# A change to a kernel

A Trainium2 kernel in Tile. Each change is traced through the code before it is run; then its result is given, and at the end why.

## The inputs

From the reference program:

~~~python
D_MODEL = 2048
BATCH = 1
SEQ = 256
DEPTH = 2
S5_WIDTH = D_MODEL
S5_GROUP = 16
S5_GROUPS = S5_WIDTH // S5_GROUP
S5_STATE = 64
S5_DT_MIN = 1e-3
S5_DT_MAX = 1e-1
ATT_HEADS = 16
ATT_HEAD_DIM = D_MODEL // ATT_HEADS
Q_LORA = 512
KV_LORA = 512
IDX_HEADS = 16
IDX_DIM = 128
IDX_TOPK = 256
Q_BLOCK = 128
DSA_IN_WIDTH = Q_LORA + KV_LORA + IDX_DIM + IDX_HEADS
REL_BUCKETS = 32
REL_MAX_DIST = 128
MOE_GROUPS = 4
MOE_PER_GROUP = 8
MOE_EXPERTS = MOE_GROUPS * MOE_PER_GROUP
MOE_TOPK = 2
MOE_FF = 256
DN_ALPHA = (2 * DEPTH) ** 0.25
DN_BETA = (8 * DEPTH) ** -0.25
N_S5_LAYERS = (DEPTH + 1) // 2
N_DSA_LAYERS = DEPTH // 2
LN_EPS = 1e-5
RMS_EPS = 1e-6
kernel_name = "hybrid_s5_dsa_hmoe_deepnorm"
~~~

The reference program's inputs, by name, type and shape:

~~~text
x: float32 [1, 256, 2048]
rel_bias: float32 [32, 16]
s5_w_in: float32 [1, 2048, 2048]
s5_a_re: float32 [1, 128, 64]
s5_a_im: float32 [1, 128, 64]
s5_log_dt: float32 [1, 128]
s5_b_re: float32 [1, 128, 64, 16]
s5_b_im: float32 [1, 128, 64, 16]
s5_c_re: float32 [1, 128, 16, 64]
s5_c_im: float32 [1, 128, 16, 64]
s5_d: float32 [1, 128, 16]
s5_w_glu: float32 [1, 2048, 2048]
s5_w_out: float32 [1, 2048, 2048]
dsa_w_in: float32 [1, 2048, 1168]
dsa_q_norm: float32 [1, 512]
dsa_kv_norm: float32 [1, 512]
dsa_w_uq: float32 [1, 512, 2048]
dsa_w_qidx: float32 [1, 512, 2048]
dsa_w_uk: float32 [1, 16, 128, 512]
dsa_w_uv: float32 [1, 16, 512, 128]
dsa_w_out: float32 [1, 2048, 2048]
moe_w_group: float32 [2, 2048, 4]
moe_b_group: float32 [2, 4]
moe_w_expert: float32 [2, 2048, 32]
moe_b_expert: float32 [2, 32]
moe_w_gate: float32 [2, 32, 2048, 256]
moe_w_up: float32 [2, 32, 2048, 256]
moe_w_down: float32 [2, 32, 256, 2048]
ln_mix_g: float32 [2, 2048]
ln_mix_b: float32 [2, 2048]
ln_ffn_g: float32 [2, 2048]
ln_ffn_b: float32 [2, 2048]
~~~

## The kernel

This version passes the check below. Parts that the changes do not touch are left out, as marked.

~~~python
import itertools
import math
from contextlib import ExitStack
import concourse.bass as bass
import concourse.tile as tile
from concourse import mybir
from concourse.bass import ds
from concourse._compat import with_exitstack
F32 = mybir.dt.float32
F32R = mybir.dt.float32r
BF16 = mybir.dt.bfloat16
I32 = mybir.dt.int32
AF = mybir.ActivationFunctionType
OP = mybir.AluOpType
AX = mybir.AxisListType
D = 2048
L = 256
P = 128
KC = D // P
CB = 512
NBLK = D // CB
GP = 16
NST = 64
NPAIR = 64
ALPHA = 4.0 ** 0.25
MAGIC = 1.5 * 2.0 ** 23
# ... lines 27 to 32 stand in the diff
TOPK = 64
NEXP = 32
CAP = 32
WCAP = 64
NQ = NEXP // 4
FF = 256
# ... lines 39 to 43 left out
def dram(ap, offset, dims):
    return bass.AP(tensor=ap.tensor, offset=ap.offset + offset, ap=dims)
@with_exitstack
def kernel_body(ctx: ExitStack, tc: tile.TileContext, A, out):
    nc = tc.nc
    V, S, G, T = nc.vector, nc.scalar, nc.gpsimd, nc.tensor
    const = ctx.enter_context(tc.tile_pool(name="const", bufs=1))
    ringp = ctx.enter_context(tc.tile_pool(name="ring", bufs=RING))
    accp = ctx.enter_context(tc.tile_pool(name="accp", bufs=1, reuse_waits="tile"))
    def mm(o, l, r, start, stop):
        T.matmul(o, l, r, start=start, stop=stop)
    def keep_warm(p, n):
        for _ in range(n):
            mm(p[:, 0:P], ident, ident, True, True)
# ... lines 58 to 61 left out
    def parts(src, dst):
        S.activation(dst[0], src, AF.Copy)
        V.tensor_tensor(dst[1], src, dst[0].bitcast(F32), op=OP.subtract)
# ... lines 65 to 72 left out
    def new_acc():
        accs.append(accp.tile([P, 2, D], F32, name="acc", tag="acc"))
    plan = []
    issued = []
    spare, spare_pool, last_spare = set(), [None], {}
    def issue():
        i = len(issued)
        if i < len(plan):
            t = (spare_pool[0] if i in spare else ringp).tile([P, 4096], F32, name="ring", tag="ring")
            plan[i](t)
            issued.append(t)
    taken = [0]
    def take():
        t = issued[taken[0]]
        taken[0] += 1
        return t
    def col_block(w, cols, rows_p, rows_c):
        def f(t):
            nc.sync.dma_start(t.rearrange("p (c n) -> p c n", c=KC),
                              dram(w, cols, [[rows_p, P], [rows_c, KC], [1, CB // 2]]))
        return f
    between = []
    def w_in_first(t):
        for k in range(2):
            nc.sync.dma_start(t.rearrange("p (c n) -> p c n", c=KC)[:, 8 * k:8 * k + 8],
                              dram(A["s5_w_in"], k * 8 * D, [[KC * D, P], [D, 8], [1, CB // 2]]))
            while between:
                between.pop(0)()
    def w_in_blk(b):
        return col_block(A["s5_w_in"], b * 256, KC * D, D)
    def w_glu_blk(b):
        return col_block(A["s5_w_glu"], b * 256, D, P * D)
    def out_blk(w, b, h):
        def f(t):
            nc.sync.dma_start(t.rearrange("p (c n) -> p c n", c=8),
                              dram(w, h * 8 * P * D + b * CB, [[D, P], [P * D, 8], [1, CB]]))
        return f
    def gb(g, b, i):
        def f(t):
            nc.sync.dma_start(t[:, 0:D], dram(A[g], i * D, [[0, P], [1, D]]))
            nc.sync.dma_start(t[:, D:2 * D], dram(A[b], i * D, [[0, P], [1, D]]))
        return f
# ... lines 115 to 125 stand in the diff
                plan.append(out_blk(A["s5_w_out"], b, h))
        plan.append(gb("ln_mix_g", "ln_mix_b", 0))
    accs = []
    class _Acc:
        def __getitem__(self, k):
            return accs[-1][k]
    acc = _Acc()
    ident = const.tile([P, P], F32, name="ident")
    def iota_diff(t):
        G.iota(t, pattern=[[1, P]], base=0, channel_multiplier=-1, allow_small_or_imprecise_dtypes=True)
    iota_diff(ident)
    V.tensor_scalar(ident, ident, 0.0, None, op0=OP.is_equal)
    def bucket_runs():
# ... lines 139 to 143 left out
        arr = [int(b[max(255 - i, 0)]) for i in range(384)]
        runs, st = [], 0
        for i in range(1, 385):
            if i == 384 or arr[i] != arr[st]:
                runs.append((st, i, arr[st]))
                st = i
        return runs
    lnp = ctx.enter_context(tc.tile_pool(name="lnp", bufs=1))
    drp = ctx.enter_context(tc.tile_pool(name="dad", bufs=1, space=bass.MemoryType.DRAM))
    scr = drp.tile([HEADS, P, 384], F32, name="scr")
    def bias_rows(relT, arr):
# ... lines 155 to 166 stand in the diff
            for c2 in range(2):
                for h in range(2):
                    T.transpose(p[:, c2 * 256 + h * 128:c2 * 256 + (h + 1) * 128], src[:, h, c + c2::KC], ident)
            S.activation(xT[:, c - c0:c - c0 + 2, :], p.rearrange("p (a b) -> p a b", a=2), AF.Copy)
    def s5():
        with ExitStack() as ph:
            big = ph.enter_context(tc.tile_pool(name="s5big", bufs=2, reuse_waits="tile"))
            late = ExitStack()
            prm = late.enter_context(tc.tile_pool(name="s5p", bufs=1, reuse_waits="tile"))
            prep, pbs = ExitStack(), ExitStack()
            keep = pbs.enter_context(tc.tile_pool(name="s5k", bufs=1, side="right", reuse_waits="tile"))
            ppb = pbs.enter_context(tc.tile_pool(name="s5pb", bufs=1, side="right", space=bass.MemoryType.PSUM, reuse_waits="tile"))
            tmp = prep.enter_context(tc.tile_pool(name="s5t", bufs=1, side="right", reuse_waits="tile"))
            pu = ph.enter_context(tc.tile_pool(name="s5u", bufs=1, space=bass.MemoryType.PSUM, reuse_waits="tile"))
            pro = prep.enter_context(tc.tile_pool(name="s5pro", bufs=3, space=bass.MemoryType.PSUM, reuse_waits="tile"))
            def small(name, shape):
                return tmp.tile(shape, F32, name=name)
            are = small("are", [64, 128]); aim = small("aim", [64, 128]); ldt = small("ldt", [64, 2])
            x = big.tile([P, 2, D], F32, name="x", tag="big")
            nc.sync.dma_start(ldt, dram(A["s5_log_dt"], 0, [[2, 64], [1, 2]]))
# ... lines 187 to 193 stand in the diff
                    nc.sync.dma_start(braw[i], dram(A[n], 0, [[P * GP, 64], [GP, P], [1, GP]]))
            between.append(load_b)
            issue()
            tbp = late.enter_context(tc.tile_pool(name="s5tb", bufs=2, reuse_waits="tile"))
            crp = late.enter_context(tc.tile_pool(name="s5c", bufs=3, reuse_waits="tile"))
            cr = {}
            def st_cr(cb, eng):
                cr[cb] = [crp.tile([P, NST], F32, name=f"cr{i}") for i in range(2)]
                for i, n in enumerate(("s5_c_re", "s5_c_im")):
                    eng.dma_start(cr[cb][i], dram(A[n], cb * P * NST, [[NST, P], [1, NST]]))
            for cb in range(3):
# ... lines 205 to 218 stand in the diff
                k = small(name + "k", [64, n]); f = small(name + "f", [64, n]); q = small(name + "q", [64, n])
                e = keep.tile([64, n], F32, name=name + "e"); s = small(name + "s", [64, n])
                si = tmp.tile([64, n], I32, name=name + "si")
                xc = small(name + "x", [64, n])
                fill = list(fill)
                def nxt():
# ... lines 225 to 230 left out
                V.tensor_scalar(k, k, MAGIC, None, op0=OP.subtract)
# ... lines 232 to 248 left out
                    nxt()
                return e, s
            v64 = lambda t: t.rearrange("p (a b) -> p a b", a=2)
            xr = small("xr", [64, 128]); th = small("th", [64, 128])
            phi = small("phi", [64, 128])
            t1 = small("t1", [64, 128]); t2 = small("t2", [64, 128]); fr = small("fr", [64, 128])
# ... lines 255 to 267 stand in the diff
                    S.activation(tb[cb][1][:, j, :], iot, AF.Identity, scale=PHI[:, pr:pr + 1], bias=cmag)
            def st_f(cb):
                V.scalar_tensor_tensor(fl(tb[cb][0]), fl(tb[cb][1]), MAGIC, fl(tb[cb][0]), op0=OP.subtract, op1=OP.subtract)
            keep_warm(pro.tile([P, 512], F32, name="mm"), W_S5[0])
            dt, _ = expm1_exp("dt", ldt, 2, [])
            V.tensor_scalar(are, are, -1e-4, None, op0=OP.min)
            dtb = dt[:, :, None].to_broadcast([64, 2, 64])
            V.tensor_tensor(v64(xr), v64(are), dtb, op=OP.mult)
            V.tensor_tensor(v64(th), v64(aim), dtb, op=OP.mult)
            def angle():
                V.tensor_tensor(fr, phi, t1, op=OP.subtract)
                S.activation(sn, fr, AF.Sin, scale=TWO_PI)
                S.activation(sh, fr, AF.Sin, scale=PI_LO)
            def to_phi():
# ... lines 282 to 288 stand in the diff
            pus = {}
            def st_u(cb, c0=0, c1=KC):
# ... lines 291 to 299 stand in the diff
                    mm(p[:, 0:L], w[:, c, (cb % 2) * 128:(cb % 2 + 1) * 128], xT[:, c, :], c == 0, c == KC - 1)
                if c1 < KC:
# ... lines 302 to 308 stand in the diff
                transpose_x(x, xT, pro, (2 * k,))
                if 2 <= k < 6:
                    st_u(0, 2 * (k - 2), 2 * (k - 1))
            r, em1 = expm1_exp("r", xr, 128, [
                lambda: V.tensor_scalar(phi, th, 1.0 / (2.0 * math.pi), None, op0=OP.mult),
                lambda: V.tensor_scalar(t1, phi, MAGIC, MAGIC, op0=OP.add, op1=OP.subtract),
                lambda: x_tr(0), lambda: x_tr(1), angle, to_phi, lambda: x_tr(2),
                lambda: V.tensor_tensor(den, are, are, op=OP.mult),
                lambda: V.tensor_tensor(t1, aim, aim, op=OP.mult),
                lambda: V.tensor_tensor(den, den, t1, op=OP.add),
                lambda: V.scalar_tensor_tensor(s2, sh, -2.0, sh, op0=OP.mult, op1=OP.mult)])
            zT = big.tile([P, KC, L], F32, name="zT", tag="big")
            pb = [ppb.tile([P, GP, 64], F32, name=f"pb{i}", bufs=1) for i in range(2)]
            def st_pb(i, g):
                for k in range(8 * g, 8 * g + 8):
                    T.transpose(pb[i][:, k, :], braw[i][:, :, k], ident[0:64, 0:64])
# ... lines 325 to 331 left out
            V.tensor_tensor(ni, r, sn, op=OP.mult)
            V.reciprocal(den, den)
            V.scalar_tensor_tensor(nr, s2, 1.0, em1, op0=OP.add, op1=OP.mult)
            V.tensor_tensor(t1, ni, aim, op=OP.mult)
            V.tensor_tensor(nr, nr, s2, op=OP.add)
            V.tensor_tensor(ki, ni, are, op=OP.mult)
            V.tensor_tensor(kr, nr, are, op=OP.mult)
            V.tensor_tensor(t2, nr, aim, op=OP.mult)
            V.tensor_tensor(kr, kr, t1, op=OP.add)
            V.tensor_tensor(ki, ki, t2, op=OP.subtract)
            V.tensor_tensor(kr, kr, den, op=OP.mult)
# ... lines 343 to 442 stand in the diff
                V.scalar_tensor_tensor(y, uT[cb], DD[:, cb:cb + 1], yp[:, 0:L], op0=OP.mult, op1=OP.add)
                S.activation(y2, y, AF.Square, scale=math.sqrt(0.044715))
            def st_g2(cb):
                y, y2, yp = yy[cb]
                V.scalar_tensor_tensor(y2, y2, 1.0, y, op0=OP.add, op1=OP.mult)
                S.activation(y2, y2, AF.Tanh, scale=SQ2PI)
            def st_g3(cb):
# ... lines 450 to 455 stand in the diff
                             start=(cb == 0 and ob % 2 == 0), stop=cb == KC - 1, skip_group_check=True)
            gx = []
            def st_x(c0, c1):
                if c0 == 0:
                    gx.extend((pu.tile([P, 2, L], F32, name="u"), take().rearrange("p (c n) -> p c n", c=KC)))
                for c in range(c0, c1):
# ... lines 462 to 524 stand in the diff
            st_glu(cb - 1, range(NG))
            st_y(cb); st_g1(cb); st_g2(cb); st_g3(cb)
            st_x(14, 15)
            st_glu(cb, range(NG))
            st_x(15, 16)
            for _ in range(NG // 2 + 1):
                issue()
            sT = [big.tile([P, KC, L], F32R, name="sTr", tag="big")]
            tgs = []
# ... lines 534 to 541 stand in the diff
                S.activation(tg, src, AF.Tanh, scale=0.25)
                V.scalar_tensor_tensor(tg, tg, 1.0, zT[:, ob, :], op0=OP.add, op1=OP.mult)
                tgs.append((ob, tg))
            late.close()
            wk = ph.enter_context(tc.tile_pool(name="s5w2", bufs=1, reuse_waits="tile"))
            spl = ph.enter_context(tc.tile_pool(name="s5sp", bufs=3, reuse_waits="tile"))
# ... lines 548 to 555 stand in the diff
                ws[i] = split(spl, ws["w"][:, (i % 8) * 512:(i % 8 + 1) * 512])
                if i % 8 == 7:
                    issue()
            w_split(0)
            todo = [lambda ob=ob: st_sig(ob, gl[ob // 2][:, ob % 2, :]) for ob in range(NG)]
            todo += [lambda ob=ob: st_sig(NG + ob, gx[0][:, ob, :]) for ob in range(2)]
            for c in range(0, KC, 4):
                parts(fl(zT[:, c:c + 4]), [fl(t[:, c:c + 4]) for t in (zr, zl)])
                if c == 0:
# ... lines 565 to 571 stand in the diff
                    for i, (a, b) in enumerate(((0, 0), (0, 1), (1, 0))):
                        for c2 in range(2):
                            for k in range(2):
                                n = c2 * 256 + k * 128
                                T.matmul(pg[:, k, :], ws[8 * o + c // 2][a][:, n:n + 128], (zr, zl)[b][:, c + c2, :],
                                         start=c + c2 + k + i == 0, stop=c + c2 == KC - 1 and i == 2, skip_group_check=True)
# ... lines 578 to 586 stand in the diff
            return out_proj(lambda c, h: [t[:, c, h * 128:(h + 1) * 128] for t in sT], po, spl, todo)()
    def out_proj(parts_of, pmm, spl, todo=()):
        stt = lnp.tile([P, 2, NBLK, 6], F32, name="ln_st")
        w, ws, po, rest, at = {}, {}, {}, list(todo), [0]
        N = 16 * NBLK
        def w_split(i):
            if i >= N:
                return
            if i % 8 == 0:
                w[0] = take().rearrange("p (c n) -> p c n", c=8)
# ... lines 597 to 599 left out
        def evac(b, h):
            bs = slice(b * CB, (b + 1) * CB)
            p = po[b][h]
            rest.append(lambda: V.scalar_tensor_tensor(acc[:, h, bs], acc[:, h, bs], ALPHA, p, op0=OP.mult, op1=OP.add))
            rest.append(lambda: V.bn_stats(stt[:, h, b, :], acc[:, h, bs]))
# ... lines 605 to 614 left out
                    po[b] = [pmm[b % 2].tile([P, 512], F32, name="mm") for _ in range(2)]
# ... lines 616 to 647 left out
    def ln_start(stt):
        if isinstance(stt, tuple):
            stt, gbt = stt
        else:
            gbt = take()
# ... lines 653 to 657 left out
        return mv, ve, gbt[:, 0:D], gbt[:, D:2 * D]
    def layer_norm(stt):
        mv, ve, g, b = ln_start(stt)
        cut = lambda t, q: t.rearrange("p (k c) -> p k c", c=KC)[:, :, 4 * q:4 * q + 4]
        def centre(q, h):
            V.scalar_tensor_tensor(cut(acc[:, h], q), cut(acc[:, h], q), mv[:, h, 0:1], cut(g, q), op0=OP.subtract, op1=OP.mult)
        rs = newton_rsqrt(ve, 2, [lambda q=q, h=h: centre(q, h) for q in range(2) for h in range(2)])
        def shift(q, h):
            V.scalar_tensor_tensor(cut(acc[:, h], q), cut(acc[:, h], q), rs[:, h:h + 1], cut(b, q), op0=OP.mult, op1=OP.add)
        return centre, shift, rs
    def last_norm(stt):
        with ExitStack() as ph:
            one = ph.enter_context(tc.tile_pool(name="fin", bufs=1, reuse_waits="tile"))
            ps = ph.enter_context(tc.tile_pool(name="finp", bufs=1, space=bass.MemoryType.PSUM, reuse_waits="tile"))
# ... lines 672 to 683 left out
            N = CB
            cs = [slice(c, c + N) for c in range(0, D, N)]
            row = ident[0:1, 0:1].to_broadcast([1, P])
            po = []
            for k, s in enumerate(cs):
                po.append(ps.tile([P, N], F32, name=f"po{k}"))
                mm(po[k], row, b[0:1, s], True, False)
            keep_warm(ps.tile([P, N], F32, name="junk"), W_END)
            def centre(h, s):
                V.scalar_tensor_tensor(acc[:, h, s], acc[:, h, s], mv[:, h, 0:1], g[:, s], op0=OP.subtract, op1=OP.mult)
            def store(h, s):
                nc.sync.dma_start(dram(out, h * P * D + s.start, [[D, P], [1, N]]), acc[:, h, s])
# ... lines 696 to 699 left out
            V.tensor_scalar(dg, ident, y[:, 1:2], None, op0=OP.mult)
            def shift(k):
                s = cs[k]
                V.scalar_tensor_tensor(acc[:, 0, s], acc[:, 0, s], y[:, 0:1], b[:, s], op0=OP.mult, op1=OP.add)
# ... lines 704 to 706 left out
            for k, s in enumerate(cs):
                if k > 1:
                    centre(1, s)
                mm(po[k], dg, acc[:, 1, s], False, True)
                S.activation(acc[:, 1, s], po[k], AF.Copy)
# ... lines 712 to 715 left out
    def gu_part(n, li, e, half):
        def f(t):
            for i in range(2):
                nc.sync.dma_start(t[:, i * D:(i + 1) * D],
                                  dram(A[n], (li * NEXP + e + i) * D * FF + half * 8 * FF, [[KC * FF, P], [1, 8 * FF]]))
        return f
    def dn_cols(li, e, half):
        def f(t):
            for j in range(2):
                nc.sync.dma_start(t[:, j * D:(j + 1) * D].rearrange("p (j n) -> p j n", j=2),
                                  dram(A["moe_w_down"], (li * NEXP + e + j) * FF * D + half * 1024,
                                       [[2 * D, P], [D, 2], [1, 1024]]))
        return f
    def dn_all(li, e):
        def f(t):
            nc.sync.dma_start(t, dram(A["moe_w_down"], (li * NEXP + e) * FF * D, [[2 * D, P], [1, 2 * D]]))
        return f
    def plan_moe(li):
        todo = []
        for qd in range(NQ):
            if qd == NQ - 1:
                at_gb = len(todo)
                todo.append(lambda t: None)
            for half in range(2):
                for n in ("moe_w_gate", "moe_w_up"):
                    for i in range(2):
                        todo.append(gu_part(n, li, 4 * qd + 2 * i, half))
            if qd < NQ - 1:
                for e in range(4):
                    todo.append(dn_all(li, 4 * qd + e))
            else:
                for half in range(2):
                    for i in range(2):
                        todo.append(dn_cols(li, 4 * qd + 2 * i, half))
        i = RING - 1
        while i < len(todo):
            spare.add(len(plan) + i)
            last_spare[li] = len(plan) + i
            i += RING + (i + RING < at_gb)
        plan.extend(todo)
    def moe(li, stt):
        with ExitStack() as ph:
            pool = lambda st, n, b, **k: st.enter_context(tc.tile_pool(name=n, bufs=b, reuse_waits="tile", **k))
            PS = dict(space=bass.MemoryType.PSUM)
# ... lines 760 to 763 left out
            prp = pool(pre, "mopre", 1, side="right")
# ... lines 765 to 773 left out
            G.dma_start(wge, dram(A["moe_w_group"], li * D * 4, [[KC * 4, P], [4, KC], [1, 4]]))
            G.dma_start(wex, dram(A["moe_w_expert"], li * D * NEXP, [[KC * NEXP, P], [NEXP, KC], [1, NEXP]]))
            bT = prp.tile([P, KC], F32, name="bT")
            G.dma_start(bT, dram(A["ln_mix_b"], li * D, [[KC, P], [1, KC]]))
            rbias = prp.tile([P, 36], F32, name="rbias")
            G.dma_start(rbias[:, 0:32], dram(A["moe_b_expert"], li * 32, [[0, P], [1, 32]]))
            G.dma_start(rbias[:, 32:36], dram(A["moe_b_group"], li * 4, [[0, P], [1, 4]]))
            S.activation(wr[:, :, 0:32], wex, AF.Copy)
            S.activation(wr[:, :, 32:36], wge, AF.Copy)
# ... lines 783 to 785 left out
            G.tensor_tensor(bw, wr, bT[:, :, None].to_broadcast([P, KC, 36]), op=OP.mult)
            gbr = sm("gbr", [8, 2, 256], F32R); gbl = sm("gbl", [8, 2, 256], F32R)
            id8 = sm("id8", [8, 8], F32R)
            for i, n in enumerate(("ln_ffn_g", "ln_ffn_b")):
                G.dma_start(gb8[:, i], dram(A[n], li * D, [[256, 8], [1, 256]]))
            slot1 = sm("slot1", [P, WCAP])
            G.iota(slot1, pattern=[[1, WCAP]], base=1, channel_multiplier=0, allow_small_or_imprecise_dtypes=True)
            slotp = sm("slotp", [P, 1])
            for j in range(4):
                G.iota(slotp[CAP * j:CAP * j + CAP], pattern=[[1, 1]], base=1, channel_multiplier=1,
                       allow_small_or_imprecise_dtypes=True)
            identb = sm("identb", [P, P], BF16)
            G.tensor_copy(identb, ident)
            trib = sm("trib", [P, P], BF16)
            G.memset(trib, 1.0)
            G.affine_select(trib, trib, pattern=[[1, P]], compare_op=OP.is_gt, fill=0.0, base=0, channel_multiplier=-1)
            oneb = sm("oneb", [P, P], BF16)
            G.memset(oneb, 1.0)
            gl = sm("gl", [P, 2, 16]); el = sm("el", [P, 2, 40])
            rp = sm("rp", [P, 2, 2, 8]); gr8 = sm("gr8", [P, 2, 8])
            for t in (gl, el, rp, gr8):
                G.memset(t, PAD)
            G.tensor_copy(id8, ident[0:8, 0:8])
            G.tensor_copy(gbr, gb8)
            G.tensor_tensor(gbl, gb8, gbr.bitcast(F32), op=OP.subtract)
            sbw = prp.tile([P, 36], F32, name="sbw")
            xT += [prp.tile([P, 4, L], F32, name=f"xT{i}") for i in range(1, 4)]
            xr = one.tile([P, 2, D], F32R, name="xr")
            xl = one.tile([P, 2, D], F32R, name="xl")
            pl = plg.tile([P, 2, 256], F32, name="pl")
            pjk = pool(pre, "mjk", 2, side="right", **PS)
# ... lines 817 to 825 left out
            keep_warm(pmm.tile([P, 512], F32, name="mm"), 8)
            centre, shift, rs = layer_norm(stt)
# ... lines 828 to 877 left out
            p = pmm.tile([P, 512], F32, name="mm")
# ... lines 879 to 887 left out
            pt = pl.rearrange("p a b -> p (a b)")
# ... lines 889 to 920 left out
            wk = pool(ph, "mow", 2)
# ... lines 922 to 930 left out
            def xs_tile():
                return wk.tile([P, KC, P], F32, name="xs")
            def gather(ohr, q, xs):
                p = pmm.tile([P, 512], F32, name="mm")
# ... lines 935 to 943 left out
                p = pmm.tile([P, 512], F32, name="mm")
# ... lines 945 to 954 left out
            def act_part(gu, g):
                sg = wk.tile([P, FF], F32, name="sg", bufs=1)
                S.activation(sg, gu[:, 0:FF], AF.Silu)
                hh = wk.tile([P, FF], F32, name="hh", bufs=1)
# ... lines 959 to 961 left out
                p = pmm.tile([P, 512], F32, name="mm")
# ... lines 963 to 969 left out
                    p = pmm.tile([P, 512], F32, name="mm")
# ... lines 971 to 989 left out
            def scatter(y, sc, b, h, first=False):
                ps = psc.tile([P, 512], F32, name="ps")
# ... lines 992 to 1008 left out
                p = pmm.tile([P, 512], F32, name="mm")
# ... lines 1010 to 1071 left out
                            p = pmm.tile([P, 512], F32, name="mm")
# ... lines 1073 to 1117 left out
            for qd in range(NQ):
# ... lines 1119 to 1133 left out
                hh = act_part(gu, gsl[qd])
# ... lines 1135 to 1176 left out
    def dsa(stt):
        att = 128.0 ** -0.5
        spans = ((0, 0, 128), (1, 128, 384))
        with ExitStack() as ph:
            pool = lambda st, n, b, **k: st.enter_context(tc.tile_pool(name=n, bufs=b, reuse_waits="tile", **k))
            PS = dict(space=bass.MemoryType.PSUM)
# ... lines 1183 to 1192 left out
            for h, a, b in spans:
                G.affine_select(cpen[:, a:b], cpen[:, a:b], pattern=[[-1, b - a]], compare_op=OP.is_ge, fill=NEG,
                                base=h * 128, channel_multiplier=1)
# ... lines 1196 to 1198 left out
            ki = one.tile([P, 2, 144], F32, name="ki")
            CUTS = (0, 390, 780, 1168)
            ps = ExitStack()
            ptr = pool(ph, "dtr", 2, **PS)
            pj = pool(ps, "dpj", 1, **PS)
            pp = [[pj.tile([P, 512], F32, name=f"pj{h}{i}") for h in range(2)] for i in range(3)]
# ... lines 1205 to 1275 left out
            wk = pool(ph, "daw", 2)
# ... lines 1277 to 1327 left out
            rs = st_rs(todo[2:])
# ... lines 1329 to 1335 left out
                p = pmm.tile([P, 512], F32, name="mm")
# ... lines 1337 to 1410 left out
                p2 = [(pmm, poo)[o % 2].tile([P, 512], F32, name="mm") for _ in range(2)]
# ... lines 1412 to 1426 left out
            hk, uk, sc, pe, pt, sms, wu = {}, {}, {}, {}, {}, {}, {}
# ... lines 1428 to 1450 left out
                p = pmm.tile([P, 512], F32, name="mm")
# ... lines 1452 to 1475 left out
            def st_pt(hd):
                p = poo.tile([P, 512], F32, name="mm")
                for i in range(3):
                    T.transpose(p[:, i * 128:(i + 1) * 128], pe[hd][:, i * 128:(i + 1) * 128], ident)
                pt[hd] = wk.tile([P, 384], F32, name="pT")
                V.tensor_copy(pt[hd], p[:, 0:384])
            def st_o(hd):
                po = poo.tile([P, 512], F32, name="mm")
# ... lines 1484 to 1538 left out
def kernel(**inputs):
# ... lines 1540 to 1551 left out
    for i, (shape, dtype) in enumerate(_OUTS):
        dt = _mybir.dt.from_np(_np.dtype(dtype))
        outs.append(nc.dram_tensor(f"out_{i}_dram", shape, dt, kind="ExternalOutput").ap())
# ... lines 1555 to 1559 left out
~~~

## The check

Each version is built for the chip and then run in the instruction-level simulator with its race detector on. The run must end, and the outputs must be finite and agree with the reference within bounds. A version can fail by a data race, a semaphore race, a deadlock, NaN or inf, wrong values, a read of memory that it has not written, or a refusal by the build. The simulator fills memory that was never written with NaN and refuses most reads of bytes that still belong to an earlier tile. Tile gives a tile its slot at its first write; tiles of one tag take their slots in the order in which the code first writes them, while other ready work may be reordered; a deadlock over slots is found when the kernel is built.

## Change 1, to the kernel above

~~~diff
--- before.py
+++ after.py
@@ -27,6 +27,7 @@
 TWO_PI = 6.2831850051879883
 PI_LO = TWO_PI / 2
 SQ2PI = math.sqrt(2.0 / math.pi)
+C2 = L // 2
 LN_EPS = 1e-5
 RMS_EPS = 1e-6
 HEADS = 16
@@ -115,11 +116,12 @@
     def plan_s5():
         plan.append(w_in_first)
         plan.append(w_in_blk(1))
-        for b in range(4):
+        plan.append(w_in_blk(2))
+        for b in range(2):
             plan.append(w_glu_blk(b))
+        for b in range(3, 8):
+            plan.append(w_in_blk(b))
         for b in range(2, 8):
-            plan.append(w_in_blk(b))
-        for b in range(4, 8):
             plan.append(w_glu_blk(b))
         for b in range(4):
             for h in range(2):
@@ -155,12 +157,13 @@
         G.dma_start(relT, dram(A["rel_bias"], 0, [[1, HEADS], [HEADS, 32]]))
         for s0, s1, b in bucket_runs():
             G.tensor_copy(arr[:, s0:s1], relT[:, b:b + 1].to_broadcast([HEADS, s1 - s0]))
-        G.dma_start(scr, arr[:, None, :].to_broadcast([HEADS, P, 384]))
-    def load_x(dst, between=None):
+    def bias_out(arr, k):
+        G.dma_start(scr[:, 32 * k:32 * k + 32], arr[:, None, :].to_broadcast([HEADS, 32, 384]))
+    def load_x(dst, between=None, apart=P * D, step=D):
         for h in range(2):
             if h and between:
                 between()
-            nc.sync.dma_start(dst[:, h], dram(A["x"], h * P * D, [[D, P], [1, D]]))
+            nc.sync.dma_start(dst[:, h], dram(A["x"], h * apart, [[step, P], [1, D]]))
     def transpose_x(src, xT, pool, cs, c0=0):
         for c in cs:
             p = pool.tile([P, 512], F32, name="mm")
@@ -187,7 +190,7 @@
             def small_loads():
                 nc.sync.dma_start(are, dram(A["s5_a_re"], 0, [[128, 64], [1, 128]]))
                 nc.sync.dma_start(aim, dram(A["s5_a_im"], 0, [[128, 64], [1, 128]]))
-            load_x(x, small_loads)
+            load_x(x, small_loads, D, 2 * D)
             braw = [small(f"braw{i}", [64, P, GP]) for i in range(2)]
             def load_b():
                 for i, n in enumerate(("s5_b_re", "s5_b_im")):
@@ -205,14 +208,22 @@
                 st_cr(cb, nc.sync)
             for _ in range(RING - 1):
                 issue()
-            iot = prm.tile([P, L], F32, name="iot")
-            G.iota(iot, pattern=[[1, L]], base=0, channel_multiplier=0, allow_small_or_imprecise_dtypes=True)
+            iot = prm.tile([P, C2], F32, name="iot")
+            G.iota(iot, pattern=[[2, C2]], base=0, channel_multiplier=0, allow_small_or_imprecise_dtypes=True)
             cmag = prm.tile([P, 1], F32, name="cmag"); V.memset(cmag, MAGIC)
             chpi = prm.tile([P, 1], F32, name="chpi"); V.memset(chpi, math.pi / 2)
             par = prm.tile([P, 2], F32, name="par")
             V.tensor_reduce(par[:, 0:1], ident.rearrange("p (a b c) -> p a b c", a=4, b=2)[:, :, 0, :],
                             axis=AX.XY, op=OP.add)
             V.tensor_scalar(par[:, 1:2], par[:, 0:1], -1.0, 1.0, op0=OP.mult, op1=OP.add)
+            pr2 = prm.tile([P, 2], F32, name="pr2")
+            V.tensor_reduce(pr2[:, 0:1], ident.rearrange("p (a b c) -> p a b c", a=2, b=2)[:, :, 0, :],
+                            axis=AX.XY, op=OP.add)
+            V.tensor_scalar(pr2[:, 1:2], pr2[:, 0:1], -1.0, 1.0, op0=OP.mult, op1=OP.add)
+            bd = prm.tile([P, P], F32, name="bd")
+            bdr = prm.tile([P, 8], F32, name="bdr")
+            V.tensor_reduce(bdr, ident.rearrange("p (a b) -> p a b", a=8), axis=AX.X, op=OP.add)
+            G.tensor_copy(bd.rearrange("p (a b) -> p a b", a=8), bdr[:, :, None].to_broadcast([P, 8, 16]))
             warm = small("warm", [1, 1])
             S.activation(warm, cmag[0:1], AF.Silu)
             def expm1_exp(name, x, n, fill):
@@ -255,13 +266,13 @@
             sn = small("sn", [64, 128]); sh = small("sh", [64, 128])
             s2 = small("s2", [64, 128]); nr = small("nr", [64, 128]); ni = small("ni", [64, 128])
             den = small("den", [64, 128]); kr = keep.tile([64, 128], F32, name="kr"); ki = keep.tile([64, 128], F32, name="ki")
-            pp = prm.tile([P, 5, 64], F32, name="pp")
-            RR, PHI, KR, KI, DD = (pp[:, i, :] for i in range(5))
+            pp = prm.tile([P, 10, 64], F32, name="pp")
+            RR, PHI, KR, KI, AI, AR, NAI, KR2, KI2, DD = (pp[:, i, :] for i in range(10))
             tb = {}
             fl = lambda t: t.rearrange("p a b -> p (a b)")
             def st_km(cb, j0=0, j1=4):
                 if j0 == 0:
-                    tb[cb] = [tbp.tile([P, 4, L], F32, name=n) for n in ("ang", "kk")]
+                    tb[cb] = [tbp.tile([P, 4, C2], F32, name=n) for n in ("ang", "kk")]
                 for j in range(j0, j1):
                     pr = 4 * cb + j
                     S.activation(tb[cb][0][:, j, :], iot, AF.Copy, scale=PHI[:, pr:pr + 1])
@@ -282,7 +293,7 @@
                 pt = pro.tile([P, 512], F32, name="mm")
                 T.transpose(pt[:, 64:128], phi, ident[0:64, 0:64])
                 V.tensor_copy(PHI, pt[:, 64:128])
-            NG = 8
+            NG = 4
             gl = []
             win, wgl = {}, {}
             uT, bt, ct, ec, gg = {}, {}, {}, {}, {}
@@ -291,9 +302,6 @@
                 if c0 == 0:
                     if cb % 2 == 0:
                         win[cb // 2] = take().rearrange("p (c n) -> p c n", c=KC)
-                        if cb == 2:
-                            for i in range(NG // 2):
-                                wgl[i] = take().rearrange("p (c n) -> p c n", c=KC)
                     pus[cb] = pu.tile([P, 512], F32, name="u")
                 w, p = win[cb // 2], pus[cb]
                 for c in range(c0, c1):
@@ -302,7 +310,7 @@
                     return
                 if cb % 2 == 1:
                     issue()
-                uT[cb] = wk.tile([P, L], F32, name="uT", bufs=3)
+                uT[cb] = wk.tile([P, L], F32, name="uT", bufs=4)
                 S.activation(uT[cb], p[:, 0:L], AF.Copy)
             xT = big.tile([P, KC, L], F32, name="xT", tag="big")
             def x_tr(k):
@@ -343,100 +351,139 @@
             V.tensor_tensor(ki, ki, den, op=OP.mult)
             st_f(0)
             pt = pro.tile([P, 512], F32, name="mm")
-            for i, q in ((0, r), (2, kr), (3, ki)):
+            for i, q in enumerate((r, kr, ki, ni, nr)):
                 T.transpose(pt[:, i * 64:(i + 1) * 64], q, ident[0:64, 0:64])
-            V.tensor_copy(pp[:, 0, :], pt[:, 0:64])
-            V.tensor_copy(pp[:, 2:4, :], pt[:, 128:256].rearrange("p (a b) -> p a b", a=2))
-            E = accp.tile([P, 2, 64, 2, GP], F32, name="E", tag="acc")
-            G.memset(E[:, :, 0:16], 0.0)
-            G.memset(E[:, :, 16:64], 0.0)
+            V.tensor_copy(pp[:, 2:5, :], pt[:, 64:256].rearrange("p (a b) -> p a b", a=3))
+            V.tensor_scalar(AR, pt[:, 256:320], 1.0, None, op0=OP.add)
+            S.activation(RR, pt[:, 0:64], AF.Square)
+            S.activation(NAI, pt[:, 192:256], AF.Copy, scale=-1.0)
+            E = accp.tile([P, 2, 2, 64, GP], F32, name="E", tag="acc")
             prep.close()
             wk = late.enter_context(tc.tile_pool(name="s5w", bufs=2, reuse_waits="tile"))
-            d16 = wk.tile([16, 128], F32, name="d16", tag="y", bufs=1)
+            w1 = wk.tile([P, 64], F32, name="w1", tag="y", bufs=1)
+            w2 = wk.tile([P, 64], F32, name="w2", tag="y2", bufs=1)
+            V.tensor_tensor(KR2, KR, AR, op=OP.mult)
+            V.tensor_tensor(w1, KI, NAI, op=OP.mult)
+            V.tensor_tensor(KI2, KR, AI, op=OP.mult)
+            V.tensor_tensor(w2, KI, AR, op=OP.mult)
+            V.tensor_tensor(KR2, KR2, w1, op=OP.add)
+            V.tensor_tensor(KI2, KI2, w2, op=OP.add)
+            d16 = wk.tile([16, 128], F32, name="d16", bufs=1)
             G.dma_start(d16, dram(A["s5_d"], 0, [[128, 16], [1, 128]]))
             def make_E(q, n=1):
                 sl, w = slice(16 * q, 16 * (q + n)), 16 * n
-                mt = [wk.tile([P, 4, L], F32, name=f"p{i}", tag=f"p{i}", bufs=1).rearrange("p a b -> p (a b)")[:, 0:GP * w].rearrange(
+                mt = [wk.tile([P, 4, C2], F32, name=f"p{i}", tag=f"p{i}", bufs=1).rearrange("p a b -> p (a b)")[:, 0:GP * w].rearrange(
                     "p (b c) -> p b c", b=GP) for i in range(4)]
-                krb = KR[:, None, sl].to_broadcast([P, GP, w])
-                kib = KI[:, None, sl].to_broadcast([P, GP, w])
-                for i, (k, c) in enumerate(((0, krb), (1, kib), (0, kib), (1, krb))):
-                    V.tensor_tensor(mt[i], pb[k][:, :, sl], c, op=OP.mult)
-                for hh in range(2):
-                    ps = slice(64 * hh, 64 * hh + 64)
-                    vv = [m[ps].rearrange("p a b -> p b a") for m in mt]
-                    V.tensor_tensor(E[ps, 0, sl, hh, :], vv[0], vv[1], op=OP.subtract)
-                    V.tensor_tensor(E[ps, 1, sl, hh, :], vv[2], vv[3], op=OP.add)
-            bias_rows(wk.tile([HEADS, 32], F32, name="relT", tag="y2", bufs=1),
-                      wk.tile([HEADS, 384], F32, name="arr", tag="ct", bufs=3))
+                for s, (k0, k1) in enumerate(((KR2, KI2), (KR, KI))):
+                    krb = k0[:, None, sl].to_broadcast([P, GP, w])
+                    kib = k1[:, None, sl].to_broadcast([P, GP, w])
+                    for i, (k, c) in enumerate(((0, krb), (1, kib), (0, kib), (1, krb))):
+                        V.tensor_tensor(mt[i], pb[k][:, :, sl], c, op=OP.mult)
+                    vv = [m.rearrange("p a b -> p b a") for m in mt]
+                    V.tensor_tensor(E[:, s, 0, sl, :], vv[0], vv[1], op=OP.subtract)
+                    V.tensor_tensor(E[:, s, 1, sl, :], vv[2], vv[3], op=OP.add)
+            arr = wk.tile([HEADS, 384], F32, name="arr", bufs=1)
+            bias_rows(wk.tile([HEADS, 32], F32, name="relT", bufs=1), arr)
             ps, gs_ = ExitStack(), ExitStack()
             pbx = ps.enter_context(tc.tile_pool(name="s5bx", bufs=1, space=bass.MemoryType.PSUM, reuse_waits="tile"))
-            py = pu2 = ps.enter_context(tc.tile_pool(name="s5y", bufs=1, space=bass.MemoryType.PSUM, reuse_waits="tile"))
+            py = ps.enter_context(tc.tile_pool(name="s5y", bufs=1, space=bass.MemoryType.PSUM, reuse_waits="tile"))
             def st_ec(cb):
                 ec[cb] = [wk.tile([P, 2, NST], F32, name=f"ec{i}") for i in range(2)]
                 for i in range(2):
                     for j in range(2):
                         S.activation(ec[cb][i][:, j, :], cr[cb][i], AF.Copy, scale=par[:, j:j + 1])
-            def st_tr(cb, p=None):
-                if p is None:
-                    p = pu.tile([P, 512], F32, name="u")
+            ebs = [prm.tile([P, 4, 4, 2, GP], F32, name=f"eb{i}") for i in range(3)]
+            for t in ebs:
+                G.memset(t, 0.0)
+            def st_eb(cb):
+                for hh in range(2):
+                    h = slice(64 * hh, 64 * hh + 64)
+                    G.tensor_copy(ebs[cb % 3][h, :, :, hh, :], E[h, :, :, 4 * cb:4 * cb + 4].rearrange("p s i q k -> p (s i) q k"))
+            def both(cb, s, i):
+                return ebs[cb % 3][:, 2 * s + i].rearrange("p q h k -> p (q h k)")
+            ptc, k0 = {}, {}
+            def st_tr(cb):
+                p = ptr.tile([P, 512], F32, name="te")
+                for s in range(2):
+                    for i in range(2):
+                        n = (2 * s + i) * 128
+                        T.transpose(p[:, n:n + 128], both(cb, s, i), ident)
+                pc = ptc[cb] = ptr.tile([P, 512], F32, name="tc")
                 for i in range(2):
-                    T.transpose(p[:, i * 128:(i + 1) * 128],
-                                E[:, i, 4 * cb:4 * cb + 4].rearrange("p a b c -> p (a b c)"), ident)
-                    T.transpose(p[:, 256 + i * 128:256 + (i + 1) * 128], ec[cb][i].rearrange("p a b -> p (a b)"), ident)
-                bt[cb] = wk.tile([P, 2, P], F32, name="bt")
-                S.activation(bt[cb], p[:, 0:256].rearrange("p (a b) -> p a b", a=2), AF.Copy)
-                ct[cb] = wk.tile([P, 3, P], F32, name="ct", bufs=3)
-                S.activation(ct[cb][:, 0, :], p[:, 256:384], AF.Copy)
-                S.activation(ct[cb][:, 1:3, :], p[:, 256:512].rearrange("p (a b) -> p a b", a=2), AF.Copy, scale=-1.0)
+                    T.transpose(pc[:, i * 128:(i + 1) * 128], ec[cb][i].rearrange("p a b -> p (a b)"), ident)
+                ct[cb] = wk.tile([P, 2, 2, P], F32, name="ct", bufs=4)
+                S.activation(ct[cb][:, 1, 0, :], pc[:, 0:128], AF.Copy)
+                S.activation(ct[cb][:, 1, 1, :], pc[:, 128:256], AF.Copy, scale=-1.0)
+                bt[cb] = wk.tile([P, 2, 2, 2, P], F32, name="bt", bufs=1)
+                for q in range(2):
+                    S.activation(bt[cb][:, q].rearrange("p a b c -> p (a b c)"), p, AF.Copy, scale=pr2[:, q:q + 1])
+            def st_k0(cb):
+                for i in range(2):
+                    mm(ptc[cb][:, 256:384], both(cb, 1, i), ct[cb][:, 1, i, :], i == 0, i == 1)
+            def st_ca(cb):
+                t = wk.tile([P, 2, P], F32, name="ca", bufs=1).rearrange("p a (q k) -> p a q k", q=4)
+                c = [ct[cb][:, 1, i, :].rearrange("p (q k) -> p q k", q=4)[:, None].to_broadcast([P, 2, 4, 32]) for i in range(2)]
+                o = ct[cb][:, 0].rearrange("p a (q k) -> p a q k", q=4)
+                f = [pp[:, j:j + 2, 4 * cb:4 * cb + 4][:, :, :, None].to_broadcast([P, 2, 4, 32]) for j in (5, 4)]
+                V.tensor_tensor(o, c[0], f[0], op=OP.mult)
+                V.tensor_tensor(t, c[1], f[1], op=OP.mult)
+                V.tensor_tensor(o, o, t, op=OP.add)
+            def st_k0e(cb):
+                k0[cb] = wk.tile([P, P], F32, name="k0", bufs=3)
+                V.tensor_tensor(k0[cb], ptc[cb][:, 256:384], bd, op=OP.mult)
             def st_sc(cb):
                 ang, kk = map(fl, tb[cb])
                 S.activation(kk, ang, AF.Abs)
                 S.activation(ang, ang, AF.Sin, scale=-TWO_PI)
                 S.activation(kk, kk, AF.Sin, scale=-TWO_PI, bias=chpi)
             bx = {}
-            def st_bu(cb, b2):
-                bx[cb, b2] = pbx.tile([P, 2, 2, L], F32, name="bx")
-                for i in range(2):
-                    for j in range(2):
-                        q = 2 * b2 + j
-                        rs = slice(32 * q, 32 * q + 32)
-                        mm(bx[cb, b2][:, j, i, :], bt[cb][rs, i, :], uT[cb][rs, :], True, True)
-            def st_in(cb, b2):
-                if b2 == 0:
-                    gg[cb] = [wk.tile([P, 4, L], F32, name=n, bufs=1) for n in ("gr", "gi")]
-                t = [wk.tile([P, 2, L], F32, name=n, bufs=1) for n in ("t1", "t2")]
-                sl = slice(2 * b2, 2 * b2 + 2)
-                st, ctb = (tb[cb][i][:, sl, :] for i in range(2))
-                gr, gi = (gg[cb][i][:, sl, :] for i in range(2))
-                br, bi = bx[cb, b2][:, :, 0, :], bx[cb, b2][:, :, 1, :]
+            def st_bu(cb):
+                p = bx[cb] = pbx.tile([P, 4, 2, C2], F32, name="bx")
+                for q in range(2):
+                    for i in range(2):
+                        for s in range(2):
+                            for h in range(2):
+                                rs = slice(64 * h, 64 * h + 64)
+                                mm(p[:, 2 * h + q, i, :], bt[cb][rs, q, s, i, :], uT[cb][rs, s * C2:(s + 1) * C2],
+                                   s == 0, s == 1)
+            def st_in(cb):
+                gg[cb] = [wk.tile([P, 4, C2], F32, name=n, bufs=1) for n in ("gr", "gi")]
+                t = [wk.tile([P, 4, C2], F32, name=n, bufs=1) for n in ("t1", "t2")]
+                st, ctb = tb[cb]
+                gr, gi = gg[cb]
+                br, bi = bx[cb][:, :, 0, :], bx[cb][:, :, 1, :]
                 V.tensor_tensor(gr, br, ctb, op=OP.mult)
                 V.tensor_tensor(t[0], bi, st, op=OP.mult)
                 V.tensor_tensor(t[1], br, st, op=OP.mult)
                 V.tensor_tensor(gi, bi, ctb, op=OP.mult)
                 V.tensor_tensor(fl(gr), fl(gr), fl(t[0]), op=OP.add)
                 V.tensor_tensor(fl(gi), fl(gi), fl(t[1]), op=OP.subtract)
-            def st_scan(cb, b2):
-                for j in range(2 * b2, 2 * b2 + 2):
+            def st_scan(cb):
+                for j in range(4):
                     pr = 4 * cb + j
-                    rb = RR[:, pr:pr + 1].to_broadcast([P, L])
+                    rb = RR[:, pr:pr + 1].to_broadcast([P, C2])
                     for g in gg[cb]:
                         V.tensor_tensor_scan(g[:, j, :], rb, g[:, j, :], 0.0, op0=OP.mult, op1=OP.add)
             prods = {}
             def st_p(cb):
                 st, ctb = map(fl, tb[cb])
                 gr, gi = map(fl, gg[cb])
-                p = [wk.tile([P, 4, L], F32, name=f"p{i}", tag=f"p{i}", bufs=1) for i in range(4)]
-                for i, (a, b) in enumerate(((gr, ctb), (gi, st), (gr, st), (gi, ctb))):
-                    V.tensor_tensor(fl(p[i]), a, b, op=OP.mult)
+                p = [wk.tile([P, 4, C2], F32, name=f"p{i}", tag=f"p{i}", bufs=1) for i in range(4)]
+                V.tensor_tensor(fl(p[0]), gr, ctb, op=OP.mult)
+                V.scalar_tensor_tensor(fl(p[1]), gi, -1.0, st, op0=OP.mult, op1=OP.mult)
+                V.tensor_tensor(fl(p[2]), gr, st, op=OP.mult)
+                V.tensor_tensor(fl(p[3]), gi, ctb, op=OP.mult)
                 prods[cb] = p
             yy = {}
             def st_y(cb):
                 yp = py.tile([P, 512], F32, name="yp")
-                for i, ci in enumerate((0, 1, 2, 2)):
-                    for q in range(4):
-                        mm(yp[32 * q:32 * q + 32, 0:L], ct[cb][:, ci, 32 * q:32 * q + 32], prods[cb][i][:, q, :],
-                           i == 0, i == 3)
+                T.matmul(yp[:, 0:C2], k0[cb], uT[cb][:, 0:C2], start=True, stop=False, skip_group_check=True)
+                for i in range(4):
+                    for s in range(2):
+                        for q in range(4):
+                            o, m = yp[32 * q:32 * q + 32], prods[cb][i][:, q, :]
+                            T.matmul(o[:, C2:L] if s else o[:, 1:C2], ct[cb][:, s, i // 2, 32 * q:32 * q + 32],
+                                     m if s else m[:, 0:C2 - 1], start=False, stop=i == 3, skip_group_check=True)
                 yy[cb] = [wk.tile([P, L], F32, name="y", tag="y", bufs=1), wk.tile([P, L], F32, name="y2", bufs=1), yp]
             def st_g1(cb):
                 y, y2, yp = yy[cb]
@@ -450,6 +497,9 @@
                 y, y2, yp = yy[cb]
                 V.scalar_tensor_tensor(zT[:, cb, :], y2, 1.0, y, op0=OP.add, op1=OP.mult)
             def st_glu(cb, obs):
+                if not wgl:
+                    for i in range(NG // 2):
+                        wgl[i] = take().rearrange("p (c n) -> p c n", c=KC)
                 for ob in obs:
                     w = wgl[ob // 2]
                     T.matmul(gl[ob // 2][:, ob % 2, :], w[:, cb, (ob % 2) * 128:(ob % 2 + 1) * 128], zT[:, cb, :],
@@ -462,63 +512,76 @@
                     for k in range(2):
                         T.matmul(gx[0][:, k, :], gx[1][:, c, k * 128:(k + 1) * 128], zT[:, c, :],
                                  start=c + k == 0, stop=c == KC - 1, skip_group_check=True)
-            make_E(0)
+            make_E(0, 2)
+            st_eb(0)
             st_ec(0)
             st_sc(0)
             st_u(0, 8, KC)
-            make_E(1)
-            pt = py.tile([P, 512], F32, name="yp")
-            st_tr(0, pt)
-            st_bu(0, 0)
+            st_u(1)
             pt = py.tile([P, 512], F32, name="yp")
             T.transpose(pt[:, 0:16], d16, ident[0:16, 0:16])
             V.tensor_copy(DD[:, 0:16], pt[:, 0:16])
+            st_eb(1)
+            st_eb(2)
+            make_E(2, 2)
+            pbs.close()
+            ptr = gs_.enter_context(tc.tile_pool(name="s5tr", bufs=1, side="right", space=bass.MemoryType.PSUM, reuse_waits="tile"))
+            pgl = gs_.enter_context(tc.tile_pool(name="s5g", bufs=1, side="right", space=bass.MemoryType.PSUM, reuse_waits="tile"))
+            gl += [pgl.tile([P, 2, L], F32, name=f"gl{i}") for i in range(NG // 2)]
+            st_tr(0)
             st_km(1)
-            st_ec(1); st_u(1, 0, 8)
+            st_ec(1)
+            st_u(2, 0, 8)
+            st_bu(0)
+            st_k0(0)
+            st_ca(0)
+            st_k0e(0)
+            st_tr(1)
+            st_u(2, 8, KC)
             for cb in range(KC):
                 nx = cb + 2
-                st_in(cb, 0)
+                st_in(cb)
                 if cb:
                     st_y(cb - 1)
+                if cb + 1 < KC:
+                    st_k0(cb + 1)
                 if cb > 1:
-                    st_glu(cb - 2, range(0, NG // 2))
-                st_bu(cb, 1)
-                if cb == 0:
-                    st_u(1, 8, KC); st_tr(1)
+                    st_glu(cb - 2, range(NG))
+                elif cb + 1 < KC:
+                    st_u(cb + 3, 0, 8)
+                if cb + 1 < KC:
+                    st_bu(cb + 1)
                 if cb:
                     st_g1(cb - 1)
                 if cb + 1 < KC:
-                    st_f(cb + 1); st_sc(cb + 1)
-                st_scan(cb, 0)
+                    st_f(cb + 1)
+                    st_sc(cb + 1)
+                st_scan(cb)
                 if cb:
                     st_g2(cb - 1)
+                if cb + 1 < KC:
+                    st_ca(cb + 1)
+                    st_k0e(cb + 1)
                 if nx < KC:
                     st_ec(nx)
-                    st_u(nx)
-                else:
-                    st_x(*((0, 9) if nx == KC else (9, 14)))
-                st_in(cb, 1)
+                    if nx + 1 < KC and cb > 1:
+                        st_u(nx + 1, 0, 8)
+                    st_tr(nx)
+                    if nx + 1 < KC:
+                        st_u(nx + 1, 8, KC)
+                if nx + 1 >= KC:
+                    st_x(*((0, 6), (6, 12), (12, 14))[nx + 1 - KC])
                 if cb:
                     st_g3(cb - 1)
-                if cb + 1 < KC:
-                    st_bu(cb + 1, 0)
-                if nx < KC:
-                    st_tr(nx)
                 if nx + 1 < KC:
                     st_cr(nx + 1, G)
+                    st_eb(nx + 1)
                 if nx == KC:
                     new_acc()
                     load_x(accs[-1])
-                st_scan(cb, 1)
-                if cb == 0:
-                    make_E(2, 2)
+                if 4 <= cb < 8:
+                    bias_out(arr, cb - 4)
                 st_p(cb)
-                if cb == 1:
-                    pbs.close()
-                    pgl = gs_.enter_context(tc.tile_pool(name="s5g", bufs=1, side="right", space=bass.MemoryType.PSUM, reuse_waits="tile"))
-                    gl += [pgl.tile([P, 2, L], F32, name=f"gl{i}") for i in range(NG // 2)]
-                if cb > 1:
-                    st_glu(cb - 2, range(NG // 2, NG))
                 if nx < KC:
                     st_km(nx)
             cb = KC - 1
@@ -534,8 +597,10 @@
             def st_sig(ob, src):
                 if tgs:
                     o1, t1 = tgs.pop()
-                    S.activation(sT[0][:, o1], t1, AF.Copy, scale=0.25)
-                    V.scalar_tensor_tensor(sT[1][:, o1], t1, 0.25, sT[0][:, o1].bitcast(F32), op0=OP.mult, op1=OP.subtract)
+                    t1 = t1.rearrange("p (s c) -> p s c", s=2)
+                    o = [t[:, o1].rearrange("p (c s) -> p s c", s=2) for t in sT]
+                    S.activation(o[0], t1, AF.Copy, scale=0.25)
+                    V.scalar_tensor_tensor(o[1], t1, 0.25, o[0].bitcast(F32), op0=OP.mult, op1=OP.subtract)
                 if src is None:
                     return
                 tg = wk.tile([P, L], F32, name="tg", tag="tg", bufs=3)
@@ -548,8 +613,9 @@
             sT.append(wk.tile([P, KC, L], F32R, name="sTl"))
             zr, zl = (wk.tile([P, KC, L], F32R, name=n) for n in ("zr", "zl"))
             ws = {}
+            NO = (KC - NG - 2) // 2
             def w_split(i):
-                if i >= 24:
+                if i >= 8 * NO:
                     return
                 if i % 8 == 0:
                     ws["w"] = take()
@@ -565,7 +631,7 @@
                     w_split(1)
             ps.close()
             pmm = ph.enter_context(tc.tile_pool(name="s5mm", bufs=3, space=bass.MemoryType.PSUM, reuse_waits="tile"))
-            for o in range(3):
+            for o in range(NO):
                 pg = pmm.tile([P, 2, L], F32, name="mm")
                 for c in range(0, KC, 2):
                     w_split(8 * o + c // 2 + 2)
@@ -578,9 +644,9 @@
                     if todo:
                         todo.pop(0)()
                 todo += [lambda ob=ob, k=k, pg=pg: st_sig(ob + k, pg[:, k, :]) for k in range(2) for ob in (NG + 2 + 2 * o,)]
-                if o == 2:
+                if o == NO - 1:
                     todo.append(lambda: st_sig(0, None))
-                if o == 1:
+                if o == NO - 2:
                     gs_.close()
                     po = [ph.enter_context(tc.tile_pool(name=f"s5po{i}", bufs=2, side="right", space=bass.MemoryType.PSUM,
                                                         reuse_waits="tile")) for i in range(2)]
~~~

### Trace

1. The diff, hunk by hunk:
 - `C2 = 128`.
 - `plan_s5`: ring order becomes in0, in1, in2, glu0, glu1, in3..7, glu2..7, out.
 - `bias_out`: the `scr` write splits into four parts. `load_x` gains `apart`/`step`; x is loaded with rows 2p+h.
 - `iot` steps by 2, with 128 columns. New `pr2`, `bd`, `bdr`. `pp` grows to 10 rows; tables halve.
 - `NG = 4`; `uT` bufs 4; the old glu take moves from `st_u` to `st_glu`.
 - Transposes of r, kr, ki, ni, nr; new `KR2`, `KI2`; `E` is [P,2,2,64,16]; new `ebs`.
 - `st_tr`, `st_k0`, `st_ca`, `st_bu`, `st_in`, `st_scan`, `st_p`, `st_y` are rewritten; PSUM tags te, tc, bx, yp, u, gl0..1.
 - Loop reordered; `st_sig` re-interleaves tokens; `NO = 5`.

2. Algebra of the two-step scan. x[:, 0] holds even tokens and x[:, 1] odd ones, so `uT` columns 0:128 are even and 128:256 odd. The state after an odd token is A²z + A·B·u_even + B·u_odd. `make_E` pairs s=0 with `(KR2, KI2)` and s=1 with `(KR, KI)`. KR2 = KR·AR + KI·NAI and KI2 = KR·AI + KI·AR, the product with A. `RR` is the square of r, and `iot` holds 0, 2, ..., 254, the matching angle. The `enumerate` puts r at 0, kr 64, ki 128, ni 192, nr 256; `pp[:, 2:5]` takes 64:256 as KR, KI, AI, and AR = nr + 1. Here nr is Re(A) − 1, since it is (s2+1)·em1 + s2. All agree.

3. Do the output signs survive? The old coefficients were Cre, −Cre, −Cim, −Cim. Now p1 carries −gi·st and `ct[:, 1]` holds Cre and −Cim with index i//2. Same sum. `st_ca` uses f = (AR, NAI) and (AI, AR): o0 = Cre·AR − Cim·AI, o1 = −Cre·AI − Cim·AR. That is C·A. Even outputs read `m[:, 0:127]` into columns 1:128, the previous state; column 0 has zero state. The direct term is `k0`, from s=1 B and C, masked by `bd` to 16-channel blocks; `bdr` makes bd 1 exactly where row and column groups agree. Correct.

4. Does `st_bu` address the right pairs? `te` holds (s,i) blocks of 128 states on channel rows. `pr2[:, 0]` is 1 on rows 0–31 and 64–95. With 64 rows at 64h, mask q selects pair 2h+q, and the output is `p[:, 2*h+q]`. Each pair takes 256 floats, so bank 0 belongs to h=0 and bank 1 to h=1. Could a start wipe an open group? Order is q, i, s, h: bank h sees start, accumulate, then the next region's start. One group is open per bank. Different row tiles go to different banks, as the Trainium skill's PSUM page demands of concurrent row tiles. This suspicion ends there.

5. Is `st_y` sound on written bits? The first matmul, start=True over [P, 0:128], clears the bank in all four quadrants and sets columns 0:128. The s=0 matmuls add on 1:128. The first s=1 matmul, start=False, finds 128:256 clear and overwrites; later i values add. The PSUM page says that a matmul without `first_mm` overwrites where the bit is clear. Column 0 never gets a stop, but the page says `last_mm` has no observable effect, and `skip_group_check=True` is on each call. All of 0:256 is written before `st_g1`.

6. PSUM count. Early: u 1, pb 2+2, pro 3 = 8. After `prep.close()`: u 1, pb 4, bx 2 (4 KiB), yp 1 = 8. After `pbs.close()`: u 1, bx 2, yp 1, te 1, tc 1, gl 2 = 8. After `ps.close()`: u 1, mm 3, te/tc/gl 4 = 8; `gs_.close()` at o=3 precedes the four po banks. By o=3 more than the six original `todo` items have been popped, assuming the printed pop occurs per c pair, so gl readers are traced.

7. Ring takes. st_u(0) takes 0, st_u(2) takes 1, st_u(4,0,8) at cb=1 takes 2 = in2. At cb=2 `st_glu(0)` takes 3, 4 = glu0, glu1, before cb=3 st_u(6) takes 5 = in3. cb=11's st_u(14) takes 9 = in7. At cb=13 `st_x(0,6)` takes 10 = glu2; `NO` takes 11–15 = glu3..7. Each odd st_u issues one after its block ends; NG//2+1 = 3 match glu0, glu1, glu2. RING's value is left out, but the passing code took index 5 after RING+1 issues, so RING is at least 5. Every take is issued. Held glu blocks drop from four to two.

8. Rotation inside the loop. At trip cb: `st_bu(cb+1)` precedes `st_tr(cb+2)`, so bt's single slot is free; preloop st_bu(0) precedes st_tr(1). tc: st_k0(cb+1) and st_k0e(cb+1) precede st_tr(cb+2). uT: st_g1(cb-1) precedes the write of uT[cb+3], leaving cb..cb+3, four. `ebs[(cb+3)%3]` overwrites cb's, last read by st_k0(cb) in trip cb−1. ct needs at most four; k0, three. u: trip 0 finishes st_u(3), trip 1 st_u(4), trip 12 st_u(15); gx takes the bank at cb=13. y tag: w1 is read before y is written. No slot waits on a later reader, so a cycle has nothing to close it.

9. Unwritten reads? `E` gets pairs 0–31 from `make_E(0, 2)` and 32–63 from `make_E(2, 2)`, all 128 partitions; st_eb(0..2) need pairs 0–11. `ebs` zero halves come from memset and stay. mt uses 16·32 = 512 floats, exactly the tile. `DD[:, 0:16]` is written before st_g1(0). `new_acc` at cb=14 follows the last E read, st_eb(15) at cb=12. `bias_out` covers 4·32 = 128 rows at cb 4–7 while `arr` has its own tag.

10. Space. Prep phase: prm adds 1280 (pp) + 6144 (ebs) + 512 (bd) + about 40 − 512, near 7.5 KB; tbp gives back 8192. Later wk adds uT 1K, ct 3.5K, bt 2K, k0 1.5K, ca 1K, arr 1.5K and small ones, and gives back 4K (gg) and 8K (p0–3). No growth.

11. Token order at the end. `st_sig` views t1 as (s c) and sT as (c s), so column s·128+c lands on token 2c+s. The residual `load_x(accs[-1])` uses defaults, natural order. st_x at cb=13, 14, 15 reads zT up to 5, 11, 13, all past their st_g3. New GpSimd operations do not touch PSUM; VectorE products take at most one PSUM input.

12. Forecast: no fault follows from the printed lines. The riskiest new access is the mixed accumulation in `yp`, closed by the full-height `start=True` matmul that clears the bank before the column-tiled `start=False` ones. Residual doubt sits in left-out lines and in the column without a stop.

Verdict before the run: it passes the check (chance of passing: 80 in 100).

### Result

The version passed the check. It also gave the right result on a Trainium2 chip.

## Why change 1 passed

A near version failed with a data race:

~~~text
PsumBankConflict: PSUM bank conflict (core 0): PE WRITE(bx_576) and the earlier PE WRITE(bx_576) both use PSUM bank 1, partitions 0-31, and nothing orders them: the earlier instruction is PE instruction #148 and engine PE is only synchronized with PE instructions through #133. PSUM collision: two Tensor Engine matmuls from different row tiles (stationary operands at SBUF partitions 0 and 32, tiling mode 32x128) write the same PSUM bank quadrant (partitions 0-127 and 0-127) without ordering. The PE array runs different row tiles of one tiling mode concurrently; on trn2 this is NRT error 1004 (PSUM_COLLISION) at 4 or more fp32 columns per matmul and silently wrong sums at 1-2 columns.
[cut]
~~~

From that version to this one (the hunks that bear on the fault; 3 others are left out):

~~~diff
--- before.py
+++ after.py
@@ -217,4 +217,8 @@
                             axis=AX.XY, op=OP.add)
             V.tensor_scalar(par[:, 1:2], par[:, 0:1], -1.0, 1.0, op0=OP.mult, op1=OP.add)
+            pr2 = prm.tile([P, 2], F32, name="pr2")
+            V.tensor_reduce(pr2[:, 0:1], ident.rearrange("p (a b c) -> p a b c", a=2, b=2)[:, :, 0, :],
+                            axis=AX.XY, op=OP.add)
+            V.tensor_scalar(pr2[:, 1:2], pr2[:, 0:1], -1.0, 1.0, op0=OP.mult, op1=OP.add)
             bd = prm.tile([P, P], F32, name="bd")
             bdr = prm.tile([P, 8], F32, name="bdr")
@@ -411,6 +415,7 @@
                 S.activation(ct[cb][:, 1, 0, :], pc[:, 0:128], AF.Copy)
                 S.activation(ct[cb][:, 1, 1, :], pc[:, 128:256], AF.Copy, scale=-1.0)
-                bt[cb] = wk.tile([P, 2, 2, P], F32, name="bt", bufs=2)
-                S.activation(bt[cb].rearrange("p a b c -> p (a b c)"), p, AF.Copy)
+                bt[cb] = wk.tile([P, 2, 2, 2, P], F32, name="bt", bufs=1)
+                for q in range(2):
+                    S.activation(bt[cb][:, q].rearrange("p a b c -> p (a b c)"), p, AF.Copy, scale=pr2[:, q:q + 1])
             def st_k0(cb):
                 for i in range(2):
@@ -433,13 +438,13 @@
                 S.activation(kk, kk, AF.Sin, scale=-TWO_PI, bias=chpi)
             bx = {}
-            def st_bu(cb, q0):
-                if q0 == 0:
-                    bx[cb] = pbx.tile([P, 4, 2, C2], F32, name="bx")
-                p = bx[cb]
-                for i in range(2):
-                    for s in range(2):
-                        for q in (q0, q0 + 2):
-                            rs = slice(32 * q, 32 * q + 32)
-                            mm(p[:, q, i, :], bt[cb][rs, s, i, :], uT[cb][rs, s * C2:(s + 1) * C2], s == 0, s == 1)
+            def st_bu(cb):
+                p = bx[cb] = pbx.tile([P, 4, 2, C2], F32, name="bx")
+                for q in range(2):
+                    for i in range(2):
+                        for s in range(2):
+                            for h in range(2):
+                                rs = slice(64 * h, 64 * h + 64)
+                                mm(p[:, 2 * h + q, i, :], bt[cb][rs, q, s, i, :], uT[cb][rs, s * C2:(s + 1) * C2],
+                                   s == 0, s == 1)
             def st_in(cb):
                 gg[cb] = [wk.tile([P, 4, C2], F32, name=n, bufs=1) for n in ("gr", "gi")]
~~~

Rows: the easiest place to break is `bx`, whose pair tiles share two banks: pairs 0 and 1 fill one, pairs 2 and 3 the other, 256 floats each. What keeps it right is `rs = slice(64 * h, 64 * h + 64)` writing only `p[:, 2 * h + q, i, :]`. All matmuls into a bank then start at the same stationary partition, 0 or 64, so no two row tiles meet in one bank. The extra pair inside those 64 rows is zeroed by `scale=pr2[:, q:q + 1]`, which is 1 on rows 0–31 and 64–95 and 0 elsewhere for q=0, and the reverse for q=1.

The near version used `rs = slice(32 * q, 32 * q + 32)` with `for q in (q0, q0 + 2)`. Within one call the two pairs hit different banks, but its second call put q=1 (partition 32) into the bank that q=0 (partition 0) had written. The message names exactly stationary partitions 0 and 32, tiling mode 32x128, both writing `bx_576`. Partitions 0 and 32 are q=0 and q=1 under `slice(32 * q, 32 * q + 32)`, so one matmul comes from the call with q0=0 and the other from the call with q0=1. The message adds that nothing orders them.

The rule is in the message and in the Trainium skill's PSUM page: different row tiles may not write one bank × quadrant at the same time.

The trace in hindsight. The forecast was right. Step 4 decided it: it gave bank 0 to h=0 and bank 1 to h=1 and cited the row-tile rule that the near version broke. The recounts agree: eight banks at each stage, take indices 3 and 4 for the first glu blocks, 512 floats in `mt`, about 7.5 KB added in `prm` against 8192 bytes returned. Step 6 assumed one `todo` pop per c pair, and the printed lines show it: `todo.pop(0)()` stands inside `for c in range(0, KC, 2):`. Step 7 inferred RING from the earlier code. The pass on simulator and chip settles the open doubt about the left-out lines for this input, and shows that column 0 without a stop did no harm in this run.

To carry over. When matmuls are split by contraction rows into tiles that share a PSUM bank, list for each bank the start partition of every stationary operand written into it, across successive calls too; for matmuls of one tiling mode in one bank quadrant they should be the same unless a wait or an explicit drain orders them.
